# A change to a kernel

A Trainium2 kernel in raw Bass. Each change is traced through the code before it is run; then its result is given, and at the end why.

## The inputs

From the reference program:

~~~python
D_MODEL = 1024
BATCH = 1
SEQ = 1024
DEPTH = 1
DEC_BATCH = 1
DEC_SEQ = 64
PAST_LEN = 256
CHUNK = 64
Q_BLOCK = 128
MIX_WIDTH = D_MODEL
N_DIFF_HEADS = 4
DIFF_HEAD_DIM = 64
DIFF_WIDTH = N_DIFF_HEADS * 2 * DIFF_HEAD_DIM
N_DSA_HEADS = 8
N_DSA_KV_HEADS = 2
DSA_HEAD_DIM = 64
DSA_WIDTH = N_DSA_HEADS * DSA_HEAD_DIM
N_IDX_HEADS = 4
IDX_HEAD_DIM = 64
DSA_TOPK = 256
N_ATTN_HEADS = N_DIFF_HEADS + N_DSA_HEADS
NUM_BUCKETS = 32
MAX_DISTANCE = 256
D_FF = -(-8 * D_MODEL // (3 * 256)) * 256
IN_SIZES = (DIFF_WIDTH, DIFF_WIDTH, DIFF_WIDTH,
            DSA_WIDTH, N_DSA_KV_HEADS * DSA_HEAD_DIM, N_DSA_KV_HEADS * DSA_HEAD_DIM,
            N_IDX_HEADS * IDX_HEAD_DIM, IDX_HEAD_DIM, N_IDX_HEADS)
IN_WIDTH = sum(IN_SIZES)
RMS_EPS = 1e-6
NEG_INF = -1e30
kernel_name = "hymba_diffattn_dsa_streaming_step"
_drawn_inputs = setup_inputs
def setup_inputs(seed: int = 0) -> dict:
    key = jax.random.key(seed)
    ks = jax.random.split(key, 32)
    nrm = lambda k, s: jax.random.normal(k, s, dtype=jnp.float32)
    D = D_MODEL
    return {
        "x_prompt": nrm(ks[0], (BATCH, SEQ, D)),
        "x_sample": nrm(ks[1], (DEC_BATCH, DEC_SEQ, D)),
        "cache_diff_k": nrm(ks[2], (DEPTH, DEC_BATCH, PAST_LEN, N_DIFF_HEADS, 2 * DIFF_HEAD_DIM)),
        "cache_diff_v": nrm(ks[3], (DEPTH, DEC_BATCH, PAST_LEN, N_DIFF_HEADS, 2 * DIFF_HEAD_DIM)),
        "cache_dsa_k": nrm(ks[4], (DEPTH, DEC_BATCH, PAST_LEN, N_DSA_KV_HEADS, DSA_HEAD_DIM)),
        "cache_dsa_v": nrm(ks[5], (DEPTH, DEC_BATCH, PAST_LEN, N_DSA_KV_HEADS, DSA_HEAD_DIM)),
        "cache_dsa_kidx": nrm(ks[6], (DEPTH, DEC_BATCH, PAST_LEN, IDX_HEAD_DIM)),
        "c_prompt": nrm(ks[7], (BATCH, D)),
        "c_sample": nrm(ks[8], (DEC_BATCH, D)),
        "w_ada": nrm(ks[9], (DEPTH, D, 6 * D)) * (0.5 * D ** -0.5),
        "b_ada": nrm(ks[10], (DEPTH, 6 * D)) * 0.01,
        "g_pre_mix": 1.0 + 0.05 * nrm(ks[11], (DEPTH, D)),
        "g_post_mix": 1.0 + 0.05 * nrm(ks[12], (DEPTH, D)),
        "g_pre_ffn": 1.0 + 0.05 * nrm(ks[13], (DEPTH, D)),
        "g_post_ffn": 1.0 + 0.05 * nrm(ks[14], (DEPTH, D)),
        "w_in": nrm(ks[15], (DEPTH, D, IN_WIDTH)) * D ** -0.5,
        "lambda_q1": 0.1 * nrm(ks[16], (DEPTH, DIFF_HEAD_DIM)),
        "lambda_k1": 0.1 * nrm(ks[17], (DEPTH, DIFF_HEAD_DIM)),
        "lambda_q2": 0.1 * nrm(ks[18], (DEPTH, DIFF_HEAD_DIM)),
        "lambda_k2": 0.1 * nrm(ks[19], (DEPTH, DIFF_HEAD_DIM)),
        "g_subln": 1.0 + 0.05 * nrm(ks[20], (DEPTH, 2 * DIFF_HEAD_DIM)),
        "w_out": nrm(ks[21], (DEPTH, MIX_WIDTH, D)) * MIX_WIDTH ** -0.5,
        "w_gate_up": nrm(ks[22], (DEPTH, D, 2 * D_FF)) * D ** -0.5,
        "w_down": nrm(ks[23], (DEPTH, D_FF, D)) * D_FF ** -0.5,
        "rel_bias_table": 0.5 * nrm(ks[24], (NUM_BUCKETS, N_ATTN_HEADS)),
    }
def setup_inputs(seed=0):
    import zlib
    import numpy as np
    out = dict(_drawn_inputs(seed))
    spreads = {}
    factors = {'b_ada': 3.025,
     'g_post_mix': 3.801,
     'g_pre_ffn': 2.864,
     'g_post_ffn': 3.899,
     'g_subln': 4.458}
    for name, (base, spread) in spreads.items():
        noise = np.random.default_rng([zlib.crc32(name.encode()), seed]).standard_normal(out[name].shape)
        drawn = base * np.exp(spread * noise) if base else spread * noise
        out[name] = __import__('jax').numpy.asarray(drawn.astype(out[name].dtype))
    for name, factor in factors.items():
        out[name] = (out[name] * factor).astype(out[name].dtype)
    return out
~~~

## The kernel

This version passes the check below. Parts that the changes do not touch are left out, as marked.

~~~python
from contextlib import ExitStack
import math
import concourse.bass as bass
import numpy as np
from concourse import mybir
ALU = mybir.AluOpType
ACT = mybir.ActivationFunctionType
F32 = mybir.dt.float32
F32R = mybir.dt.float32r
BF16 = mybir.dt.bfloat16
ARENA = 207360
D = 1024
KB = D // 128
SEQ, DEC, PAST = 1024, 64, 256
TOK = SEQ + DEC
KEYS = SEQ + PAST + DEC
NT = 9
NH_D, NH_S, NH_I, DH = 4, 8, 4, 64
# ... lines 19 to 23 left out
SCALE = DH ** -0.5
# ... lines 25 to 31 stand in the diff
          ("dq", 2, 256, 128), ("dq", 3, 384, 128),
          ("sq", 0, 1536, 128), ("sq", 1, 1664, 128), ("sq", 2, 1792, 128), ("sq", 3, 1920, 128)]
NB = len(BLOCKS)
NATURAL = [b for b, blk in enumerate(BLOCKS) if blk[0] in ("ik", "dk", "sk", "sv", "dv")]
QBLOCKS = [b for b, blk in enumerate(BLOCKS) if blk[0] in ("dq", "sq")]
TOPK_TILES = list(range(2, NT))
# ... lines 38 to 40 left out
def rows_of(t):
    return 128 if t < 8 else DEC
# ... lines 43 to 50 left out
for _t in TOPK_TILES:
    WORK0[_t] = _o
    _o += nkeys(_t)
WORK_N = _o
# ... lines 55 to 62 stand in the diff
    return j % 4 if j < ADA_FIRST else j % 2
# ... lines 64 to 76 stand in the diff
    n = len(key_blocks(s // 8))
    return [("p", s, m, q) for m in range(2 if sparse(s) else 1) for q in range((n + 3) // 4)]
def prob_part(slot, part):
    if not 2 <= slot < NSTEPS + 2:
# ... lines 81 to 83 left out
def out_half(slot):
    t, half = divmod(slot - 11, 8)
    return (t, half) if 0 <= t < NT and half < 2 else None
# ... lines 87 to 103 stand in the diff
T_ORDER += [("cache", j) for j in range(3)]
for _b in range(NB):
    if _b - 1 in NATURAL:
        T_ORDER += [("nat", _b - 1, q) for q in range(3)]
# ... lines 108 to 125 left out
def build(nc, I, O):
    ctx = ExitStack()
    with ctx:
# ... lines 129 to 132 left out
        def sem(name):
            return ctx.enter_context(nc.semaphore(name))
# ... lines 135 to 140 left out
        modT = sb("modT", [128, 48, 2])
        scaleA = sb("scaleA", [128, 2, KB, 2])
# ... lines 143 to 146 left out
        lam = sb("lam", [128, 8])
# ... lines 148 to 152 left out
        base = [0]
        arena = ctx.enter_context(nc.sbuf_tensor("arena", [128, ARENA // 4], F32))
        A0 = arena_offset(nc, arena)
        def place(name, shape, dt, off):
            size = int(np.prod(shape[1:])) * (2 if dt == BF16 else 4)
            assert off + size <= ARENA, (name, off + size)
            t = nc.alloc_sbuf_tensor_at(name, shape, dt, offset=A0 + off)
            base[0] = off + size
            return t
        def then(name, shape, dt=F32):
            return place(name, shape, dt, (base[0] + 31) // 32 * 32)
# ... lines 164 to 181 left out
        nat = then("nat", [128, 2, NT, 128])
# ... lines 183 to 185 left out
        vt = place("vt", [128, 2, KB, 128], F32, late2 + 32)
        work_off = 4 * (NH_D * KEYS + 2 * KEYS)
        cachek = place("cachek", [128, 2, 704], F32, work_off)
        onehot = then("onehot", [BUCKETS, NREL])
# ... lines 190 to 195 stand in the diff
        wout = then("wout", [128, KB, D])
        oT = then("oT", [128, 2, KB, 128])
        qt = then("qt", [128, 2, 8, 128])
        keep = then("keep", [128, 2, 1024], BF16)
        msb = then("msb", [128, D])
        junk = then("junk", [128, D])
        xt = then("xt", [128, 2, D])
        gate1 = then("gate1", [128, 2, D])
# ... lines 204 to 210 left out
        mss = sb("mss", [128, 2, NT])
# ... lines 212 to 221 stand in the diff
        ah = then("ah", [128, 2, TOK], F32R)
# ... lines 223 to 233 stand in the diff
        YB = [T[0], T[1], PJ[0]]
# ... lines 235 to 237 left out
        x2_dram = nc.dram_tensor("x2_scratch", [TOK, D], F32, kind="Internal").ap()
# ... lines 239 to 241 left out
        lo2_ready = sem("lo2_ready")
        yacc_zero = sem("yacc_zero")
# ... lines 244 to 253 left out
        a_lo = sem("a_lo")
# ... lines 255 to 261 stand in the diff
        y_stored = sem("y_stored")
# ... lines 263 to 266 left out
        ld_xt = [sem(f"ld_xt{i}") for i in range(2)]
        ld_wout = sem("ld_wout")
        ld_gate1 = sem("ld_gate1")
        lam_ready = sem("lam_ready")
        qk_done = sem("qk_done")
        biased = sem("biased")
# ... lines 273 to 276 left out
        pv_done = sem("pv_done")
# ... lines 278 to 282 left out
        m_done = sem("m_done")
        m_out = sem("m_out")
        m_squared = sem("m_squared")
        m_rms = sem("m_rms")
        x2_ready = sem("x2_ready")
        x2_squared = sem("x2_squared")
        x2_rms = sem("x2_rms")
        x2_stored = sem("x2_stored")
# ... lines 291 to 298 left out
        vchain = sem("vchain")
# ... lines 300 to 305 stand in the diff
        x_squared = sem("x_squared")
        xn_ready = sem("xn_ready")
        rms_ready = sem("rms_ready")
        pchain = sem("pchain")
        hi_ready = sem("hi_ready")
        lo_ready = sem("lo_ready")
# ... lines 312 to 328 left out
        def t_wait_free(eng, key):
# ... lines 330 to 333 left out
        def t_wait_full(eng, key):
            g = T_INDEX[key]
            eng.wait_ge(t_filled[g % 2], g // 2 + 1)
            return T[g % 2]
        def t_wait_freed(eng, key):
            g = T_INDEX[key]
            eng.wait_ge(t_freed[g % 2], g // 2 + 1)
        def filled(key):
            return t_filled[T_INDEX[key] % 2]
        def freed(key):
            return t_freed[T_INDEX[key] % 2]
# ... lines 345 to 368 left out
        def y_rows(t):
            return slice(0, 128) if t < 8 else slice(64, 128)
        def y_cols(t):
            return slice(128 * t, 128 * t + 128) if t < 8 else slice(TOK - 128, TOK)
        def store_y(sp, t):
            sp.wait_ge(y_ready, t + 1)
            dst = O["y_p"][128 * t:128 * t + 128, :] if t < 8 else O["y_s"]
            sp.dma_start(dst, yacc[y_rows(t), t, :]).then_inc(y_stored, 16)
# ... lines 377 to 410 left out
        def _(sp):
# ... lines 412 to 512 left out
            for i in range(2):
                rows = slice(128 * i, 128 * i + 128)
                sp.dma_start(vsb[:, 8 + i, 0:512], I["c_dv"][rows].rearrange("p h e -> p (h e)")).then_inc(ld_vfix, 16)
# ... lines 516 to 519 left out
            sp.dma_start(wout[:, :, :], I["w_out"].rearrange("(k p) n -> p k n", p=128)).then_inc(ld_wout, 16)
            for g in range(2):
                sp.dma_start(gate1[:, g, :], g_dram[8 * g:8 * g + 8, :].rearrange("(a k) c -> a (k c)", a=1)
                             .broadcast_to([128, D])).then_inc(ld_gate1, 16)
            def store_x2(t):
                r = rows_of(t)
                sp.wait_ge(x2_ready, t + 1)
                sp.dma_start(x2_dram[128 * t:128 * t + r, :], msb[0:r, :]).then_inc(x2_stored, 16)
            for e in range(4, 12 * NT):
# ... lines 529 to 532 left out
                if j == 10 and t >= 1:
# ... lines 534 to 544 stand in the diff
            def load_gu(slot, j):
                for part in range(2):
                    sp.dma_start(graw[:, slot, :, 128 * part:128 * part + 128],
# ... lines 548 to 560 stand in the diff
                for slot in range(2):
# ... lines 562 to 566 left out
            sp.wait_ge(gu_done, 6 * FGROUPS)
            for part, rows in enumerate((slice(0, 128), slice(64, 128))):
                n = rows.stop - rows.start
                sp.dma_start(gate2[rows, part, :], g_dram[16 + 8 * part:24 + 8 * part, :]
# ... lines 571 to 582 stand in the diff
        def _(pool):
            pool.memset(ident[:, :], 0.0).then_inc(consts, 1)
            pool.wait_ge(consts, 1)
            pool.affine_select(out=ident[:, :], in_=ident[:, :], compare_op=ALU.not_equal, fill=1.0, base=0,
# ... lines 587 to 595 left out
            def rsqrt_mean(at, n, done, p0=0):
                r = at.shape[0]
                pool.tensor_scalar(at, at, 1.0 / n, EPS, ALU.mult, ALU.add).then_inc(pchain, 1)
                pchain_n[0] += 1
                pool.wait_ge(pchain, pchain_n[0])
                pool.tensor_tensor(at, at, minus_half[p0:p0 + r, :], ALU.pow).then_inc(done, 1)
# ... lines 602 to 609 left out
            for t in range(NT):
# ... lines 611 to 615 left out
                pool.tensor_tensor(hTl[:, :, c:c + r], vt[:, t % 2, :, 0:r], hTh[:, :, c:c + r].bitcast(F32),
                                   ALU.subtract).then_inc(lo_ready, 1)
                if t < 2:
# ... lines 619 to 624 stand in the diff
                    r, n = rows_of(s // 8), nkeys(s // 8)
                    pool.wait_ge(recip_done, s + 1)
                    pool.tensor_scalar(sc[0:r, s % 3, 1, 0:n], sc[0:r, s % 3, 1, 0:n],
                                       rlam[0:r, s % 4:s % 4 + 1], 1.0, ALU.mult, ALU.mult).then_inc(lam_scaled, 1)
                if 2 <= slot < NSTEPS + 2 and not sparse(slot - 2):
                    s = slot - 2
                    pool.wait_ge(o_squared, diff_count(s))
# ... lines 632 to 648 stand in the diff
                                   ALU.subtract).then_inc(g_lo, 1)
# ... lines 650 to 662 left out
            low_gu(0, 1)
# ... lines 664 to 678 stand in the diff
            nc.scalar.activation(csil[:, :, :], cols[:, 0:16].rearrange("p (g k) -> p k g", g=2), ACT.Silu
                                 ).then_inc(silu_done, 1)
            nc.scalar.activation(subln[:, :], cols[:, 96:97], ACT.Copy, scale=1.0 - LAM_INIT).then_inc(silu_done, 1)
# ... lines 682 to 689 left out
            def square(t):
                r = rows_of(t)
                act.wait_ge(ld_x[t % 2], 16 * (t // 2 + 1))
                if t:
# ... lines 694 to 701 stand in the diff
            def row_out(j):
# ... lines 703 to 707 left out
            def chunk_evac(b, c):
# ... lines 709 to 711 left out
                bank = PJ[i % 2]
# ... lines 713 to 724 left out
                else:
                    if kind in ("sk", "ik"):
                        for o, k, m in key_pieces(c0, n):
                            for half in range(2):
                                dst = slice(64 * half, 64 * half + 64)
# ... lines 730 to 771 left out
            def nat_out(b):
                s = nat_slot[b]
                w = BLOCKS[b][3]
                for q in range(3):
# ... lines 776 to 781 left out
                    if BLOCKS[b][0] == "ik":
                        nc.scalar.activation(iwn[0:r, 4 * q:4 * q + nt, :], view[:, :, 64:68], ACT.Copy,
                                             scale=NH_I ** -0.5)
                    nc.scalar.activation(nat[0:r, s, 4 * q:4 * q + nt, 0:e], view[:, :, 0:e], ACT.Copy
                                         ).then_inc(freed(("nat", b, q)), 1)
# ... lines 787 to 805 left out
                    row_out(j)
# ... lines 807 to 812 stand in the diff
                        if T_INDEX[key] % 2 == 0:
                            prob_out(act, *key[1:], act_copy)
                if slot < NSTEPS:
                    _, _, r, n = step(slot)
                    for m in range(2):
                        act.wait_ge(biased, 2 * slot + m + 1)
                        p = sc[0:r, slot % 3, m, 0:n]
                        nc.scalar.activation(p, p, ACT.Exp, scale=-1.0, bias=nmax[0:r, slot % 4, m:m + 1],
                                             accum_out=rsum[0:r, slot % 4, m:m + 1]).then_inc(exp_done, 1)
                if 3 <= slot < NSTEPS + 3 and T_INDEX[("o", slot - 3)] % 2 == 0:
# ... lines 823 to 852 stand in the diff
            high_gu(0, 1)
            high_gu(1, 1)
            def ffn_act(g, more):
                act.wait_ge(y_added, YBANKS + 18 * g)
                for slot in range(2):
                    act.wait_ge(ld_d[slot], 16 * g + 16)
                    act_copy(dh[:, slot, :], draw[:, slot, :]).then_inc(d_hi, 1)
                def high_hidden(u):
# ... lines 861 to 863 left out
                    act_copy(ah[:, slot, c0:c0 + n], hv[:, u % 2, 0:n]).then_inc(a_hi, 1)
# ... lines 865 to 886 left out
        def _(dve):
            chain = [0]
            def link(ins):
                chain[0] += 1
                ins.then_inc(vchain, 1)
                dve.wait_ge(vchain, chain[0])
            bank = t_wait_full(dve, ("params",))
            nc.vector.tensor_copy(cols[:, :], bank[:, 0:97]).then_inc(freed(("params",)), 1)
# ... lines 895 to 899 left out
            def stats(t):
                r = rows_of(t)
                dve.wait_ge(rms_ready, t + 1)
                if t >= 2:
                    t_wait_full(dve, ("x", t - 2, 1))
                nc.vector.tensor_scalar(xn[0:r, t % 2, :], xin[0:r, t % 2, :], stat[0:r, t:t + 1], None, ALU.mult
                                        ).then_inc(xn_ready, 1)
            def modulate(t):
# ... lines 908 to 921 stand in the diff
            dve.wait_ge(ada_cols, ADA_FIRST)
            link(nc.vector.tensor_tensor(modT[:, 0:16, :], PJ[1][:, 0:32].rearrange("p (j g) -> p j g", g=2),
                                         cols[:, 48:64].rearrange("p (j a) -> p j a", a=1).broadcast_to([128, 16, 2]),
                                         ALU.add))
            link(nc.vector.scalar_tensor_tensor(
# ... lines 927 to 939 stand in the diff
# ... lines 940 to 950 left out
                if t < 8:
                    dve.wait_ge(score_acc, NH_I * (t - 1))
                    link(nc.vector.memset(work[0:64, o + n - 64:o + n], NEG))
            def topk_round(t):
                r, n, o = rows_of(t), nkeys(t), WORK0[t]
# ... lines 956 to 966 stand in the diff
                                         ALU.add))
            link(nc.vector.scalar_tensor_tensor(
                out=scaleA[:, 1, :, :], in0=modT[:, 32:40, :], scalar=1.0,
                in1=cols[:, 24:32].rearrange("p (j a) -> p j a", a=1).broadcast_to([128, KB, 2]),
                op0=ALU.add, op1=ALU.mult))
            for i, (m0, c0) in enumerate(((16, 32), (40, 40))):
                link(nc.vector.tensor_tensor(
# ... lines 974 to 985 stand in the diff
                    t, _, r, n = step(s)
                    dve.wait_ge(exp_done, 2 * s + 2)
                    link(nc.vector.reciprocal(rinv[0:r, s % 4, :], rsum[0:r, s % 4, :]))
                    if sparse(s):
                        nc.vector.tensor_copy(rlam[0:r, s % 4:s % 4 + 1], rinv[0:r, s % 4, 0:1]).then_inc(recip_done, 1)
                    else:
                        nc.vector.tensor_tensor(rlam[0:r, s % 4:s % 4 + 1], rinv[0:r, s % 4, 1:2], lam[0:r, 5:6],
                                                ALU.mult).then_inc(recip_done, 1)
                if 3 <= slot < NSTEPS + 3 and not sparse(slot - 3):
# ... lines 995 to 997 left out
                    nc.vector.tensor_scalar(ob[0:r, s % 2, :], ob[0:r, s % 2, :], oss[0:r, s % 2:s % 2 + 1], None,
                                            ALU.mult).then_inc(o_ready, 1)
# ... lines 1000 to 1016 left out
                if 1 <= slot <= NSTEPS and not sparse(slot - 1):
# ... lines 1018 to 1020 left out
                    nc.vector.scalar_tensor_tensor(out=sc[0:r, s % 3, 0, 0:n], in0=sc[0:r, s % 3, 0, 0:n],
                                                   scalar=rinv[0:r, s % 4, 0:1], in1=sc[0:r, s % 3, 1, 0:n],
                                                   op0=ALU.mult, op1=ALU.subtract).then_inc(combined, 1)
                if 2 <= slot < NSTEPS + 2:
                    s = slot - 2
                    t, i, r, _ = step(s)
                    dve.wait_ge(pv_done, s + 1)
                    if s >= 2:
                        t_wait_full(dve, ("o", s - 2))
# ... lines 1030 to 1035 left out
                    else:
                        nc.vector.tensor_copy(ob[0:r, s % 2, :], PJ[0][0:r, 0:128]).then_inc(o_read, 1)
# ... lines 1038 to 1040 left out
                        nc.vector.tensor_tensor_reduce(out=obj[0:r, :], in0=ob[0:r, s % 2, :],
                                                       in1=ob[0:r, s % 2, :], scale=1.0, scalar=0.0, op0=ALU.mult,
                                                       op1=ALU.add, accum_out=oss[0:r, s % 2:s % 2 + 1]
                                                       ).then_inc(o_squared, 1)
                if 3 <= slot < NSTEPS + 3 and T_INDEX[("o", slot - 3)] % 2 == 1:
                    head_out(dve, slot - 3, lambda out, in_, scale: nc.vector.tensor_copy(out, in_) if scale is None
# ... lines 1047 to 1061 stand in the diff
                t = tile_at(slot + 2, 4)
                if t is not None and t >= 2:
                    r, n, o = rows_of(t), nkeys(t), WORK0[t]
                    if t >= 4:
                        dve.wait_ge(qk_done, 16 * (t - 1))
                    nc.vector.tensor_scalar(keep[0:r, t % 2, 0:n], work[0:r, o:o + n], LOW / 2, NEG, ALU.is_gt,
                                            ALU.mult).then_inc(keep_ready, 1)
            def scale2(t):
                r = rows_of(t)
                dve.wait_ge(ld_x2[t % 2], 16 * (t // 2 + 1))
# ... lines 1072 to 1130 stand in the diff
            pe.wait_ge(ld_params, 16 * len(PARAM_ROWS))
            bank = t_wait_free(pe, ("params",))
            pe.transpose(bank[:, 0:97], prow[:, :], ident[0:97, 0:97]).then_inc(filled(("params",)), 1)
# ... lines 1134 to 1148 left out
            def transpose_x(t):
                r = rows_of(t)
                pe.wait_ge(xn_ready, t + 1)
                for half in range(2):
                    bank = t_wait_free(pe, ("x", t, half))
# ... lines 1154 to 1244 left out
            def transpose_probs(key):
# ... lines 1246 to 1251 left out
                bank = t_wait_free(pe, key)
                for j, (o, w) in enumerate(key_blocks(t)[4 * q:4 * q + 4]):
                    last = pe.transpose(bank[0:w, 128 * j:128 * j + r], sc[0:r, s % 3, m, o:o + w], ident[0:r, 0:r])
                last.then_inc(filled(key), 1)
            def scores(s, m):
# ... lines 1257 to 1263 left out
                if s >= 1:
                    pe.wait_ge(biased, 2 * (s - 1) + m + 1)
                keys = skD[part, (i - 4) // 2, :] if sparse(s) else kT[part, i, :]
                masked = t < 8 or sparse(s)
                for o in range(0, n, 512):
# ... lines 1269 to 1274 left out
                                         start=False, stop=True)
# ... lines 1276 to 1281 stand in the diff
                        transpose_probs(key)
                    if slot < NSTEPS:
                        scores(slot, m)
                if 3 <= slot < NSTEPS + 3:
# ... lines 1286 to 1291 left out
                    bank = t_wait_free(pe, ("o", s))
                    pe.transpose(bank[:, 0:r], ob[0:r, s % 2, :], ident[0:r, 0:r]).then_inc(filled(("o", s)), 1)
                if 2 <= slot < NSTEPS + 2:
# ... lines 1295 to 1297 left out
                    for key in prob_groups(s):
                        t_wait_freed(pe, key)
# ... lines 1300 to 1305 left out
                    for m in range(2 if sparse(s) else 1):
                        out = PJ[0][0:r, 64 * m:64 * m + 64] if sparse(s) else PJ[0][0:r, 0:128]
                        c, e = (512 + 64 * ((i - 4) // 2), 64) if sparse(s) else (128 * i, 128)
                        for j, (o, w) in enumerate(blocks):
                            vt_ = j if t < 8 else 8 + j
                            last = pe.matmul(out, aT[0:w, m, j, 0:r], vsb[0:w, vt_, c:c + e],
# ... lines 1312 to 1329 stand in the diff
                for half in range(2):
                    bank = t_wait_free(pe, ("f", t, half))
                    for j in range(4):
                        k = 4 * half + j
# ... lines 1334 to 1343 stand in the diff
                    c0, n = CHUNKS[c]
# ... lines 1345 to 1392 left out
def kernel(**inputs):
# ... lines 1394 to 1396 left out
    arrays, I, O = {}, {}, {}
    for name, arg, shape in INPUTS:
        arrays["in_" + name] = np.ascontiguousarray(inputs[arg]).reshape(shape)
        I[name] = nc.dram_tensor("in_" + name, shape, F32, kind="ExternalInput").ap()
    arrays["in_onehot"] = bias_row_onehot()
    I["onehot"] = nc.dram_tensor("in_onehot", (BUCKETS, NREL), F32, kind="ExternalInput").ap()
    for name, shape, _ in OUTPUTS:
        O[name] = nc.dram_tensor("out_" + name, shape, F32, kind="ExternalOutput").ap()
# ... lines 1405 to 1407 left out
~~~

## The check

Each version is built for the chip and then run in the instruction-level simulator with its race detector on. The run must end, and the outputs must be finite and agree with the reference within bounds. A version can fail by a data race, a semaphore race, a deadlock, NaN or inf, wrong values, a read of memory that it has not written, or a refusal by the build. The simulator fills memory that was never written with NaN and refuses most reads of bytes that still belong to an earlier tile.

## Change 1, to the kernel above

~~~diff
--- before.py
+++ after.py
@@ -25,7 +25,7 @@
 BUCKETS, MAXD = 32, 256
 NREL = 1152
 CHUNKS = [(0, 352), (352, 352), (704, 384)]
-BLOCKS = [("iq", 0, 2304, 128), ("iq", 1, 2432, 128), ("ik", 0, 2560, 68),
+BLOCKS = [("iq", 0, 2304, 128), ("ik", 0, 2560, 68), ("iq", 1, 2432, 128),
           ("dk", 0, 512, 128), ("sk", 0, 2048, 128), ("dk", 1, 640, 128), ("sv", 0, 2176, 128),
           ("dk", 2, 768, 128), ("dv", 0, 1024, 128), ("dk", 3, 896, 128), ("dv", 1, 1152, 128),
           ("dq", 0, 0, 128), ("dv", 2, 1280, 128), ("dq", 1, 128, 128), ("dv", 3, 1408, 128),
@@ -55,8 +55,8 @@
 def rounds_of(t):
     return min(256, SEQ // 4) // 8 if t < 8 else min(256, (PAST + DEC) // 4) // 8
 def dots_tile(b):
-    t = b - 2
-    return t if b >= 4 and t < NT else None
+    t = b - 1
+    return t if b >= 3 and t < NT else None
 def ada_after(b):
     return [ADA_FIRST + 2 * (b - 11), ADA_FIRST + 2 * (b - 11) + 1] if 11 <= b < 19 else []
 def ada_slot(j):
@@ -64,13 +64,16 @@
 def ada_turn(j):
     same = [i for i in range(j) if ada_slot(i) == ada_slot(j)]
     return len(same) + 1, (same[-1] if same else None)
+LAST = NT - 1
+TAIL_OUT = {1: 0, 2: 1}
+TAIL_RESIDUAL, TAIL_SQUARE, TAIL_RMS, TAIL_STORE = 3, 4, 5, 6
 EARLY = {5: 0, 8: 1}
 FGROUPS = FF // 256
 YBANKS = 3
 PAIRS = 2
 NSTEPS = 8 * NT
-SLOTS = NSTEPS + 7
-TOPK_P = 6
+SLOTS = NSTEPS + 3
+P_ROUNDS = 125
 def sparse(s):
     return s % 8 >= 4
 def prob_groups(s):
@@ -87,17 +90,19 @@
 def tile_at(slot, lag):
     t, rest = divmod(slot - lag, 8)
     return t if 0 <= t < NT and rest == 0 else None
+def p_rounds(t):
+    return max(0, min(rounds_of(t), P_ROUNDS - sum(rounds_of(u) for u in TOPK_TILES if u < t)))
 def topk_rounds_at(slot):
     out = []
     first = 0
     for t in TOPK_TILES:
-        if t > TOPK_P:
-            n, last = rounds_of(t), 8 * t - 1
-            per = -(-n // (last - first))
-            k = per * (slot - first)
+        done, n = p_rounds(t), rounds_of(t)
+        if done < n:
+            per = -(-(n - done) // (8 * t - 1 - first))
+            k = done + per * (slot - first)
             if 0 <= slot - first and k < n:
                 out.append((t, k, min(n, k + per)))
-            first += -(-n // per)
+            first += -(-(n - done) // per)
     return out
 T_ORDER = [("params",)]
 T_ORDER += [("x", t, half) for t in range(NT) for half in range(2)]
@@ -190,6 +195,7 @@
         rrow = then("rrow", [12, NREL])
         tab = then("tab", [BUCKETS, 12])
         vsb = place("vsb", [128, 11, 640], F32, shared_end)
+        ering_off = (base[0] + 31) // 32 * 32
         ering = then("ering", [128, 4, 1024])
         sc = then("sc", [128, 3, 2, 1024])
         aT = then("aT", [128, 2, 8, 128])
@@ -212,10 +218,10 @@
         h2h = place("h2h", [128, KB, TOK], F32R, 0)
         h2l = then("h2l", [128, KB, TOK], F32R)
         yacc = then("yacc", [128, NT, D])
+        yacc_end = base[0]
         graw = then("graw", [128, 2, KB, 256])
         gh = then("gh", [128, 2, KB, 256], F32R)
         gl = then("gl", [128, 2, KB, 256], F32R)
-        front = base[0]
         draw = then("draw", [128, 2, D])
         dh = then("dh", [128, 2, D], F32R)
         dl = then("dl", [128, 2, D], F32R)
@@ -223,11 +229,12 @@
         al = then("al", [128, 2, TOK], F32R)
         sg = then("sg", [128, 2, 384])
         hv = then("hv", [128, 2, 384])
-        x2in = place("x2in", [128, 2, D], F32, front)
+        x2in = place("x2in", [128, 2, D], F32, ering_off)
         x2n = then("x2n", [128, 2, D])
         v2 = then("v2", [128, 2, KB, 128])
+        assert base[0] <= yacc_end
         gate2 = place("gate2", [128, 2, D], F32, 0)
-        x2r = then("x2r", [128, 2, D])
+        x2r = then("x2r", [128, NT, D])
         S = [ps(f"S{m}", 1024) for m in range(2)]
         T = [ps(f"T{m}", 512) for m in range(2)]
         PJ = [ps(f"PJ{m}", 512) for m in range(2)]
@@ -255,7 +262,8 @@
         y_done = sem("y_done")
         y_added = sem("y_added")
         ld_gate2 = sem("ld_gate2")
-        ld_x2r = [sem(f"ld_x2r{i}") for i in range(2)]
+        ld_x2r = [sem(f"ld_x2r{i}") for i in range(NT)]
+        y_scaled = sem("y_scaled")
         y_squared = sem("y_squared")
         y_rms = sem("y_rms")
         y_ready = sem("y_ready")
@@ -300,6 +308,7 @@
         t_filled = [sem(f"t_filled{i}") for i in range(2)]
         t_freed = [sem(f"t_freed{i}") for i in range(2)]
         silu_done = sem("silu_done")
+        mod_ready = sem("mod_ready")
         ada_used = sem("ada_used")
         ada_out = sem("ada_out")
         ada_cols = sem("ada_cols")
@@ -534,11 +543,10 @@
                     store_x2(t - 1)
                     if t < NT - 1:
                         load_rows(t + 1)
-            store_x2(NT - 1)
-            sp.wait_ge(x2_stored, 16 * NT)
             w_gate_up = I["w_gu"].rearrange("(k p) n -> p k n", p=128)
             def load_x2(t):
                 r = rows_of(t)
+                sp.wait_ge(x2_stored, 16 * (t + 1))
                 if t >= 2:
                     sp.wait_ge(x2n_ready, t - 1)
                 sp.dma_start(x2in[0:r, t % 2, :], x2_dram[128 * t:128 * t + r, :]).then_inc(ld_x2[t % 2], 16)
@@ -548,13 +556,16 @@
                                  w_gate_up[:, :, bass.ds(FF * part + 128 * j, 128)]).then_inc(ld_g[slot], 16)
             def load_down(slot, j):
                 sp.dma_start(draw[:, slot, :], I["w_down"][bass.ds(128 * j, 128), :]).then_inc(ld_d[slot], 16)
+            sp.wait_ge(biased, 2 * NSTEPS)
             load_x2(0)
             load_x2(1)
+            sp.wait_ge(pv_done, NSTEPS)
             load_gu(0, 0)
             load_gu(1, 1)
             for t in range(2, NT):
+                if t == TAIL_STORE:
+                    store_x2(NT - 1)
                 load_x2(t)
-            sp.wait_ge(lo2_ready, NT)
             load_down(0, 0)
             load_down(1, 1)
             with sp.Fori(0, FGROUPS - 1) as g:
@@ -571,12 +582,9 @@
                              .rearrange("(a k) c -> a (k c)", a=1).broadcast_to([n, D])).then_inc(ld_gate2, 16)
             for t in range(NT):
                 rows = y_rows(t)
-                if t >= 2:
-                    sp.wait_ge(y_ready, t - 1)
-                sp.dma_start(x2r[rows, t % 2, :], x2_dram[128 * t:128 * t + rows_of(t), :]
-                             ).then_inc(ld_x2r[t % 2], 16)
-                if t >= 1:
-                    store_y(sp, t - 1)
+                sp.dma_start(x2r[rows, t, :], x2_dram[128 * t:128 * t + rows_of(t), :]).then_inc(ld_x2r[t], 16)
+            for t in range(NT - 1):
+                store_y(sp, t)
             store_y(sp, NT - 1)
             sp.wait_ge(y_stored, 16 * NT)
         @block.gpsimd
@@ -619,6 +627,12 @@
                     low_w(t)
             for b in range(2, NB):
                 low_w(b)
+            def rms_m(t):
+                pool.wait_ge(m_squared, t + 1)
+                rsqrt_mean(mss[0:rows_of(t), 0, t:t + 1], D, m_rms)
+            def rms_x2(t):
+                pool.wait_ge(x2_squared, t + 1)
+                rsqrt_mean(mss[0:rows_of(t), 1, t:t + 1], D, x2_rms)
             for slot in range(SLOTS):
                 if 1 <= slot <= NSTEPS and not sparse(slot - 1):
                     s = slot - 1
@@ -632,17 +646,19 @@
                     rsqrt_mean(oss[0:rows_of(s // 8), s % 2:s % 2 + 1], 128, o_rms)
                 t = tile_at(slot, 12)
                 if t is not None:
-                    pool.wait_ge(m_squared, t + 1)
-                    rsqrt_mean(mss[0:rows_of(t), 0, t:t + 1], D, m_rms)
+                    rms_m(t)
                 t = tile_at(slot, 14)
                 if t is not None:
-                    pool.wait_ge(x2_squared, t + 1)
-                    rsqrt_mean(mss[0:rows_of(t), 1, t:t + 1], D, x2_rms)
+                    rms_x2(t)
             for t in range(NT):
                 r, c = rows_of(t), 128 * t
                 pool.wait_ge(hi2_ready, t + 1)
                 pool.tensor_tensor(h2l[:, :, c:c + r], v2[:, t % 2, :, 0:r], h2h[:, :, c:c + r].bitcast(F32),
                                    ALU.subtract).then_inc(lo2_ready, 1)
+                if t == max(TAIL_OUT):
+                    rms_m(LAST)
+                if t == TAIL_RMS:
+                    rms_x2(LAST)
             def low_gu(slot, count):
                 pool.wait_ge(g_hi, count)
                 pool.tensor_tensor(gl[:, slot, :, :], graw[:, slot, :, :], gh[:, slot, :, :].bitcast(F32),
@@ -664,15 +680,28 @@
             low_gu(1, 2)
             pool.memset(spare[:, 0:1], 0.0).then_inc(a_lo, 1)
             pool.memset(spare[:, 1:2], 0.0).then_inc(a_lo, 1)
+            pool.wait_ge(lo2_ready, NT)
             pool.memset(yacc[:, :, :], 0.0).then_inc(yacc_zero, 1)
             with pool.Fori(0, FGROUPS - 1) as g:
                 ffn_pool(g, True)
             ffn_pool(FGROUPS - 1, False)
+            def add_residual(t):
+                rows = y_rows(t)
+                pool.wait_ge(y_scaled, t + 1)
+                pool.wait_ge(ld_x2r[t], 16)
+                pool.tensor_tensor(yacc[rows, t, :], yacc[rows, t, :], x2r[rows, t, :], ALU.add).then_inc(y_ready, 1)
             for t in range(NT):
                 pool.wait_ge(y_squared, t + 1)
                 if t == NT - 1:
                     pool.wait_ge(y_rms, t)
+                    pool.wait_ge(y_ready, t - 1)
                 rsqrt_mean(mss[y_rows(t), 0, t:t + 1], D, y_rms, y_rows(t).start)
+                if t == NT - 1:
+                    pool.wait_ge(y_rms, NT)
+                if t:
+                    add_residual(t - 1)
+            pool.wait_ge(y_ready, NT - 1)
+            add_residual(NT - 1)
         @block.scalar
         def _(act):
             t_wait_freed(act, ("params",))
@@ -694,8 +723,22 @@
                     act.wait_ge(x_squared, t)
                 nc.scalar.activation(S[1][0:r, :], xin[0:r, t % 2, :], ACT.Square, accum_out=stat[0:r, t:t + 1]
                                      ).then_inc(x_squared, 1)
+            def modulate_half(key, dst, norm, t):
+                g, r = int(t == 8), rows_of(t)
+                bank = t_wait_full(act, key)
+                for j in range(4):
+                    k = 4 + j
+                    last = nc.scalar.activation(dst[:, t % 2, k, 0:r], bank[:, 128 * j:128 * j + r], ACT.Identity,
+                                                scale=scaleA[:, norm, k, g:g + 1],
+                                                bias=modT[:, 24 * norm + k, g:g + 1])
+                last.then_inc(freed(key), 1)
             def high_part(t):
                 r, c = rows_of(t), 128 * t
+                if t == 0:
+                    act.wait_ge(mod_ready, 1)
+                if t >= 2:
+                    act.wait_ge(lo_ready, t - 1)
+                modulate_half(("x", t, 1), vt, 0, t)
                 for half in range(2):
                     t_wait_freed(act, ("x", t, half))
                 nc.scalar.activation(hTh[:, :, c:c + r], vt[:, t % 2, :, 0:r], ACT.Copy).then_inc(hi_ready, 1)
@@ -807,6 +850,24 @@
             act.wait_ge(lam_ready, 1)
             nc.scalar.activation(lam[:, 2:4], lam[:, 0:2], ACT.Exp).then_inc(lam_ready, 1)
             act_copy = lambda out, in_, **kw: nc.scalar.activation(out, in_, ACT.Copy, **kw)
+            def out_out(t, half):
+                r = rows_of(t)
+                act.wait_ge(m_done, 2 * t + half + 1)
+                if half == 0 and t:
+                    act.wait_ge(x2_stored, 16 * t)
+                act_copy(msb[0:r, 512 * half:512 * half + 512], PJ[1][0:r, :]).then_inc(m_out, 1)
+                if half:
+                    act.wait_ge(m_out, 2 * t + 2)
+                    if t:
+                        act.wait_ge(x2_squared, t)
+                    nc.scalar.activation(junk[0:r, :], msb[0:r, :], ACT.Square, accum_out=mss[0:r, 0, t:t + 1]
+                                         ).then_inc(m_squared, 1)
+            def square_x2(t):
+                r = rows_of(t)
+                act.wait_ge(x2_ready, t + 1)
+                act.wait_ge(m_squared, t + 1)
+                nc.scalar.activation(junk[0:r, :], msb[0:r, :], ACT.Square, accum_out=mss[0:r, 1, t:t + 1]
+                                     ).then_inc(x2_squared, 1)
             for slot in range(SLOTS):
                 for part in range(2):
                     for key in prob_part(slot, part):
@@ -823,30 +884,22 @@
                     head_out(act, slot - 3, lambda out, in_, scale: nc.scalar.activation(
                         out, in_, ACT.Copy, **({} if scale is None else {"scale": scale})))
                 if out_half(slot):
-                    t, half = out_half(slot)
-                    r = rows_of(t)
-                    act.wait_ge(m_done, 2 * t + half + 1)
-                    if half == 0 and t:
-                        act.wait_ge(x2_stored, 16 * t)
-                    act_copy(msb[0:r, 512 * half:512 * half + 512], PJ[1][0:r, :]).then_inc(m_out, 1)
-                    if half:
-                        act.wait_ge(m_out, 2 * t + 2)
-                        if t:
-                            act.wait_ge(x2_squared, t)
-                        nc.scalar.activation(junk[0:r, :], msb[0:r, :], ACT.Square, accum_out=mss[0:r, 0, t:t + 1]
-                                             ).then_inc(m_squared, 1)
+                    out_out(*out_half(slot))
                 t = tile_at(slot, 14)
                 if t is not None:
-                    r = rows_of(t)
-                    act.wait_ge(x2_ready, t + 1)
-                    act.wait_ge(m_squared, t + 1)
-                    nc.scalar.activation(junk[0:r, :], msb[0:r, :], ACT.Square, accum_out=mss[0:r, 1, t:t + 1]
-                                         ).then_inc(x2_squared, 1)
+                    square_x2(t)
             for t in range(NT):
                 r, c = rows_of(t), 128 * t
+                if t >= 2:
+                    act.wait_ge(lo2_ready, t - 1)
+                modulate_half(("f", t, 1), v2, 1, t)
                 for half in range(2):
                     t_wait_freed(act, ("f", t, half))
                 act_copy(h2h[:, :, c:c + r], v2[:, t % 2, :, 0:r]).then_inc(hi2_ready, 1)
+                if t in TAIL_OUT:
+                    out_out(LAST, TAIL_OUT[t])
+                if t == TAIL_SQUARE:
+                    square_x2(LAST)
             def high_gu(slot, load):
                 act.wait_ge(ld_g[slot], 32 * load)
                 act_copy(gh[:, slot, :, :], graw[:, slot, :, :]).then_inc(g_hi, 1)
@@ -908,14 +961,12 @@
                 g, r = int(t == 8), rows_of(t)
                 if t >= 2:
                     dve.wait_ge(lo_ready, t - 1)
-                for half in range(2):
-                    bank = t_wait_full(dve, ("x", t, half))
-                    for j in range(4):
-                        k = 4 * half + j
-                        last = nc.vector.tensor_scalar(vt[:, t % 2, k, 0:r], bank[:, 128 * j:128 * j + r],
-                                                       scaleA[:, 0, k, g:g + 1], modT[:, k, g:g + 1],
-                                                       ALU.mult, ALU.add)
-                    last.then_inc(freed(("x", t, half)), 1)
+                bank = t_wait_full(dve, ("x", t, 0))
+                for k in range(4):
+                    last = nc.vector.tensor_scalar(vt[:, t % 2, k, 0:r], bank[:, 128 * k:128 * k + r],
+                                                   scaleA[:, 0, k, g:g + 1], modT[:, k, g:g + 1],
+                                                   ALU.mult, ALU.add)
+                last.then_inc(freed(("x", t, 0)), 1)
             dve.wait_ge(freed(("params",)), 1)
             stats(0)
             stats(1)
@@ -927,13 +978,14 @@
                 out=scaleA[:, 0, :, :], in0=modT[:, 8:16, :], scalar=1.0,
                 in1=cols[:, 16:24].rearrange("p (j a) -> p j a", a=1).broadcast_to([128, KB, 2]),
                 op0=ALU.add, op1=ALU.mult))
+            nc.vector.tensor_copy(lam[:, 6:7], lam[:, 0:1]).then_inc(mod_ready, 1)
             for t in range(NT):
                 if t >= 1 and t + 1 < NT:
                     stats(t + 1)
                 modulate(t)
             nc.vector.tensor_copy(lam[:, 4:5], lam[:, 0:1]).then_inc(lam_ready, 1)
             for q in range(3):
-                t_wait_freed(dve, ("nat", 2, q))
+                t_wait_freed(dve, ("nat", 1, q))
             for t in TOPK_TILES:
                 r, n, o = rows_of(t), nkeys(t), WORK0[t]
                 for hh in range(NH_I):
@@ -956,11 +1008,9 @@
                 link(nc.vector.max(top8[0:r, :], work[0:r, o:o + n]))
                 link(nc.vector.match_replace(out=work[0:r, o:o + n], in_to_replace=top8[0:r, :],
                                              in_values=work[0:r, o:o + n], imm_value=LOW))
-            def topk(t):
-                for k in range(rounds_of(t)):
+            for t in TOPK_TILES:
+                for k in range(p_rounds(t)):
                     topk_round(t)
-            for t in range(2, TOPK_P):
-                topk(t)
             dve.wait_ge(ada_cols, N_ADA)
             link(nc.vector.tensor_tensor(modT[:, 16:48, :], S[1][:, 0:64].rearrange("p (j g) -> p j g", g=2),
                                          cols[:, 64:96].rearrange("p (j a) -> p j a", a=1).broadcast_to([128, 32, 2]),
@@ -974,12 +1024,20 @@
                     gates[:, i, :, :].rearrange("p g k -> p k g"), modT[:, m0:m0 + 8, :],
                     cols[:, c0:c0 + 8].rearrange("p (j a) -> p j a", a=1).broadcast_to([128, KB, 2]), ALU.mult))
             nc.vector.tensor_copy(lam[:, 7:8], gates[:, 0, 0, 0:1]).then_inc(gates_ready, 1)
-            topk(TOPK_P)
             bank = t_wait_full(dve, ("gates",))
             nc.vector.tensor_copy(gaterow[:, :], bank[0:32, 0:128]).then_inc(freed(("gates",)), 1)
             dve.wait_ge(lam_ready, 2)
             link(nc.vector.scalar_tensor_tensor(out=lam[:, 5:6], in0=lam[:, 2:3], scalar=LAM_INIT, in1=lam[:, 3:4],
                                                 op0=ALU.add, op1=ALU.subtract))
+            def residual(t):
+                r, g = rows_of(t), int(t == 8)
+                dve.wait_ge(m_rms, t + 1)
+                if t == 0:
+                    dve.wait_ge(ld_gate1, 32)
+                link(nc.vector.scalar_tensor_tensor(out=msb[0:r, :], in0=msb[0:r, :], scalar=mss[0:r, 0, t:t + 1],
+                                                    in1=gate1[0:r, g, :], op0=ALU.mult, op1=ALU.mult))
+                dve.wait_ge(ld_xt[t % 2], 16 * (t // 2 + 1))
+                nc.vector.tensor_tensor(msb[0:r, :], msb[0:r, :], xt[0:r, t % 2, :], ALU.add).then_inc(x2_ready, 1)
             for slot in range(SLOTS):
                 if 1 <= slot <= NSTEPS:
                     s = slot - 1
@@ -1047,15 +1105,7 @@
                              else nc.vector.tensor_scalar(out, in_, scale, None, ALU.mult))
                 t = tile_at(slot, 13)
                 if t is not None:
-                    r, g = rows_of(t), int(t == 8)
-                    dve.wait_ge(m_rms, t + 1)
-                    if t == 0:
-                        dve.wait_ge(ld_gate1, 32)
-                    link(nc.vector.scalar_tensor_tensor(out=msb[0:r, :], in0=msb[0:r, :], scalar=mss[0:r, 0, t:t + 1],
-                                                        in1=gate1[0:r, g, :], op0=ALU.mult, op1=ALU.mult))
-                    dve.wait_ge(ld_xt[t % 2], 16 * (t // 2 + 1))
-                    nc.vector.tensor_tensor(msb[0:r, :], msb[0:r, :], xt[0:r, t % 2, :], ALU.add
-                                            ).then_inc(x2_ready, 1)
+                    residual(t)
                 for t, k0, k1 in topk_rounds_at(slot):
                     for k in range(k0, k1):
                         topk_round(t)
@@ -1072,59 +1122,57 @@
                 if t >= 2:
                     for half in range(2):
                         t_wait_full(dve, ("f", t - 2, half))
-                else:
-                    dve.wait_ge(x2_rms, NT)
+                dve.wait_ge(x2_rms, t + 1)
                 nc.vector.tensor_scalar(x2n[0:r, t % 2, :], x2in[0:r, t % 2, :], mss[0:r, 1, t:t + 1], None, ALU.mult
                                         ).then_inc(x2n_ready, 1)
             def modulate2(t):
                 g, r = int(t == 8), rows_of(t)
                 if t >= 2:
                     dve.wait_ge(lo2_ready, t - 1)
-                for half in range(2):
-                    bank = t_wait_full(dve, ("f", t, half))
-                    for j in range(4):
-                        k = 4 * half + j
-                        last = nc.vector.tensor_scalar(v2[:, t % 2, k, 0:r], bank[:, 128 * j:128 * j + r],
-                                                       scaleA[:, 1, k, g:g + 1], modT[:, 24 + k, g:g + 1],
-                                                       ALU.mult, ALU.add)
-                    last.then_inc(freed(("f", t, half)), 1)
+                bank = t_wait_full(dve, ("f", t, 0))
+                for k in range(4):
+                    last = nc.vector.tensor_scalar(v2[:, t % 2, k, 0:r], bank[:, 128 * k:128 * k + r],
+                                                   scaleA[:, 1, k, g:g + 1], modT[:, 24 + k, g:g + 1],
+                                                   ALU.mult, ALU.add)
+                last.then_inc(freed(("f", t, 0)), 1)
             scale2(0)
-            scale2(1)
             for t in range(NT):
+                if t + 1 < NT:
+                    scale2(t + 1)
                 modulate2(t)
-                if t + 2 < NT:
-                    scale2(t + 2)
+                if t == TAIL_RESIDUAL:
+                    residual(LAST)
             nc.vector.memset(top8[:, 0:1], 0.0).then_inc(hv_ready, 1)
             nc.vector.memset(top8[:, 1:2], 0.0).then_inc(hv_ready, 1)
             for i in range(YBANKS):
                 nc.vector.memset(top8[:, 2 + i:3 + i], 0.0).then_inc(y_added, 1)
-            dve.wait_ge(yacc_zero, 1)
-            def ffn_dve(g):
+            def finish(t):
+                rows, g = y_rows(t), int(t == 8)
+                dve.wait_ge(y_rms, t + 1)
+                if t == 0:
+                    dve.wait_ge(ld_gate2, 32)
+                nc.vector.scalar_tensor_tensor(out=yacc[rows, t, :], in0=yacc[rows, t, :],
+                                               scalar=mss[rows, 0, t:t + 1], in1=gate2[rows, g, :],
+                                               op0=ALU.mult, op1=ALU.mult).then_inc(y_scaled, 1)
+            def ffn_dve(g, last):
                 for u in range(6):
                     n = CHUNKS[u % 3][1]
                     dve.wait_ge(silu_out, 6 * g + u + 1)
                     dve.wait_ge(a_lo, 6 * g + u + 1)
                     nc.vector.tensor_tensor(hv[:, u % 2, 0:n], sg[:, u % 2, 0:n], S[u % 2][:, 512:512 + n], ALU.mult
                                             ).then_inc(hv_ready, 1)
+                dve.wait_ge(yacc_zero, 1)
                 for u in range(18):
                     t, half = divmod(u, 2)
                     dve.wait_ge(y_done, 18 * g + u + 1)
                     at = yacc[:, t, 512 * half:512 * half + 512]
                     nc.vector.tensor_tensor(at, at, YB[u % 3][:, :], ALU.add).then_inc(y_added, 1)
+                    if last and half and t:
+                        finish(t - 1)
             with dve.Fori(0, FGROUPS - 1) as g:
-                ffn_dve(g)
-            ffn_dve(FGROUPS - 1)
-            for t in range(NT):
-                rows, g = y_rows(t), int(t == 8)
-                dve.wait_ge(y_rms, t + 1)
-                if t == 0:
-                    dve.wait_ge(ld_gate2, 32)
-                link(nc.vector.scalar_tensor_tensor(out=yacc[rows, t, :], in0=yacc[rows, t, :],
-                                                    scalar=mss[rows, 0, t:t + 1], in1=gate2[rows, g, :],
-                                                    op0=ALU.mult, op1=ALU.mult))
-                dve.wait_ge(ld_x2r[t % 2], 16 * (t // 2 + 1))
-                nc.vector.tensor_tensor(yacc[rows, t, :], yacc[rows, t, :], x2r[rows, t % 2, :], ALU.add
-                                        ).then_inc(y_ready, 1)
+                ffn_dve(g, False)
+            ffn_dve(FGROUPS - 1, True)
+            finish(NT - 1)
         @block.tensor
         def _(pe):
             pe.wait_ge(consts, 2)
@@ -1276,6 +1324,18 @@
                     elif tail:
                         last = pe.matmul(S[m][0:r, n - 128:n], identb[:, :], maskb[:, :], start=False, stop=True)
                 last.then_inc(qk_done, 1)
+            def out_projection(t, half):
+                r = rows_of(t)
+                if t == 0 and half == 0:
+                    pe.wait_ge(ld_wout, 16)
+                if 2 * t + half:
+                    pe.wait_ge(m_out, 2 * t + half)
+                for i in range(8 * t, 8 * t + 8):
+                    t_wait_freed(pe, ("o", i))
+                for k in range(KB):
+                    last = pe.matmul(PJ[1][0:r, :], oT[:, t % 2, k, 0:r], wout[:, k, 512 * half:512 * half + 512],
+                                     start=(k == 0), stop=(k == KB - 1))
+                last.then_inc(m_done, 1)
             for slot in range(SLOTS):
                 for m in range(2):
                     for key in prob_part(slot, m):
@@ -1312,18 +1372,7 @@
                                              start=(j == 0), stop=(j == len(blocks) - 1))
                     last.then_inc(pv_done, 1)
                 if out_half(slot):
-                    t, half = out_half(slot)
-                    r = rows_of(t)
-                    if t == 0 and half == 0:
-                        pe.wait_ge(ld_wout, 16)
-                    if 2 * t + half:
-                        pe.wait_ge(m_out, 2 * t + half)
-                    for i in range(8 * t, 8 * t + 8):
-                        t_wait_freed(pe, ("o", i))
-                    for k in range(KB):
-                        last = pe.matmul(PJ[1][0:r, :], oT[:, t % 2, k, 0:r], wout[:, k, 512 * half:512 * half + 512],
-                                         start=(k == 0), stop=(k == KB - 1))
-                    last.then_inc(m_done, 1)
+                    out_projection(*out_half(slot))
             for t in range(NT):
                 r = rows_of(t)
                 pe.wait_ge(x2n_ready, t + 1)
@@ -1334,10 +1383,9 @@
                         last = pe.transpose(bank[:, 128 * j:128 * j + r], x2n[0:r, t % 2, 128 * k:128 * k + 128],
                                             ident[0:r, 0:r])
                     last.then_inc(filled(("f", t, half)), 1)
-            for half in range(2):
-                t_wait_freed(pe, ("f", NT - 1, half))
+                if t in TAIL_OUT:
+                    out_projection(LAST, TAIL_OUT[t])
             pe.wait_ge(lo2_ready, NT)
-            pe.wait_ge(yacc_zero, 1)
             def ffn_pe(g):
                 for u in range(6):
                     slot, c = divmod(u, 3)
~~~

### Trace

1. The hunks, in order.
- BLOCKS: `ik` moves from index 2 to 1, `iq` 1 to index 2. `dots_tile` becomes `b - 1` for `b >= 3`.
- Constants: LAST and the TAIL_ schedule; SLOTS becomes NSTEPS + 3 = 75; P_ROUNDS = 125 with `p_rounds` and a new `topk_rounds_at`.
- Placement: `x2in`, `x2n`, `v2` go to `ering_off`; `x2r` grows to [128, NT, D].
- Semaphores: nine `ld_x2r`, `y_scaled`, `mod_ready`.
- SP: per-tile `x2_stored` waits, waits on `biased` and `pv_done`, later `store_x2(NT - 1)`, all `x2r` loads at once.
- Pool: `rms_m`, `rms_x2` in the tail, `lo2_ready` wait before the yacc memset, `add_residual`.
- Act: `modulate_half`, `out_out`, `square_x2`, tail calls.
- DVE: half modulations, split top-k, `residual`, `finish`.
- PE: `out_projection`, tail calls, two waits dropped.

2. Block order. `dots_tile(3)` is 2, so tiles 2..8 go with b = 3..9. Both `iq` blocks and `ik` have indices 0..2, so they precede b = 3. DVE now waits `t_wait_freed(dve, ("nat", 1, q))`; block 1 is `ik`, and T_ORDER makes its nat keys at `_b = 2`. Question: are block 2's evacuations complete when dots at b = 3 read them? Evacuation uses `bank = PJ[i % 2]`. If `i` counts chunks, chunk 10 of block 3 reuses the bank of chunk 8 of block 2, which would order those two chunks, but not by itself the dots. The PE lines for dots are left out; nothing printed contradicts the order.

3. Top-k counts. `rounds_of` is 32 for t = 2..7 and 10 for t = 8. `p_rounds` gives 32, 32, 32, 29, 0, 0, 0, in all 125. In slots: tile 5 has 3 left, per = 1, slots 0..2. Tile 6: ceil(32/44) = 1, slots 3..34. Tile 7: ceil(32/20) = 2, slots 35..50. Tile 8: ceil(10/12) = 1, slots 51..60. `keep` comes from `tile_at(slot + 2, 4)`, slot 8t + 2: 42, 50, 58, 66. Every tile finishes before its keep.

4. First-norm modulation on Act. It reads `scaleA` and `modT` after `act.wait_ge(mod_ready, 1)`, incremented by a DVE copy that follows the linked scaleA write. It writes `vt[:, t % 2, 4:8]`; reuse is guarded by `act.wait_ge(lo_ready, t - 1)`. The other half stays on DVE in the other T bank, since the two halves of one tile have consecutive T indices. Identity with per-partition scale and bias is legal on ScalarE, which the Trainium skill says computes func(scale·in + bias) and can read PSUM. Does Act freeing half 1 close a cycle? PE needs it for ("x", t+1, 1), and Act frees it in `high_part(t)` before it needs t + 1. The old version also blocked there on DVE after `ada_cols`. No cycle.

5. Addresses. `h2h` is 8·1088·4 = 34816 bytes, so h2h, h2l end at 69632 and yacc at 106496. work_off = 32256 and work is 4544·4 = 18176 bytes, which suggests shared_end = 50432; vsb (28160) then ends at 78592, the likely `ering_off`. x2in and x2n take 16384 bytes, all of ering, to 94976; v2 takes `sc[:, 0]` to 103168. The assert `base[0] <= yacc_end` holds, and h2h/h2l are not touched. The definition of shared_end is left out. Without the three, the second-phase chain still ends at hv, 203776, below 207360.

6. Who still uses those bytes? x2in: SP waits `biased` 144, the last bias step, after which ering has no reader in the printed lines. x2n: `scale2(0)` waits on that load. v2: `modulate2` and `modulate_half` wait for an "f" fill, which PE issues after all probability transposes; matmuls complete in program order by the Trainium skill (TensorE). graw, 106496..122880, covers sc 1, 2 and part of aT: SP waits `pv_done` 72. The yacc memset covers x2in, x2n, v2: Pool waits `lo2_ready` 9, which follows hi2_ready and all reads of v2, hence of x2n and x2in.

7. Larger overlaps. gh/gl cover wout: Act reaches `high_gu` after `out_out(8, 1)` with m_done 18. draw covers wout and oT, and SP's `lo2_ready` wait is gone. But `store_x2(8)` precedes it and waits x2_ready 9, behind m_squared 9 and m_done 18. ah covers msb: `load_x2(8)` waits x2_stored 144, and `scale2(8)` and the last "f" fill follow it. Closed.

8. Tail deadlock walk. t = 0: DVE `scale2(1)`, `modulate2(0)`. PE after f,1 issues projection (8, 0): m_out 16 and all ("o", i) freed by slot 74. Act at t = 1 copies it: x2_stored 128 comes from SP's earlier loop. PE after f,2 needs m_out 17, given by Act at t = 1. Act at t = 2 squares; Pool at t = 2 does `rms_m`. DVE at t = 3 has already issued `scale2(4)`, then `residual(8)`. Act at t = 4 squares x2; Pool at t = 5 gives x2_rms 9. SP stores at t = 6, after `load_x2(5)`, which needs only x2n_ready 4. `scale2(6)` at DVE t = 5 needs load 6, after that store; x2_ready 9 came at DVE t = 3. `scale2(8)` at DVE t = 7 needs x2_rms 9. No cycle.

9. Slots removed. For t = 8, out_half is slots 75 and 76, lags 12..14 are 76..78: exactly those moved. For t = 7 the last is 70, inside. head_out at slot 74 is the last inside 75.

10. Feed-forward and T banks. PE drops the wait for f,8 freed; `lo2_ready` 9 implies it, since Act waits both halves freed before hi2_ready 9. PE never touches yacc; DVE now waits `yacc_zero` before its first yacc add. hv and sg lie beyond yacc.

11. The end. `finish(t - 1)` runs inside the last group after u = 2t + 1 and waits y_rms t, which needs y_squared t from Act. Question: can Act square tile 0 before the group's last y_added? Those Act lines are left out; a wait for the total would hang at `finish(0)`, a per-tile wait would not. Pool consumes y_squared per tile, which fits the latter. Given that, Pool t = 1: rsqrt 1, then `add_residual(0)` on y_scaled 1. Pool t = 8: y_ready is 7 = t - 1; rsqrt 9; `add_residual(7)` needs y_scaled 8, from finish(7) after u = 17. finish(8) needs y_rms 9; `add_residual(8)` follows. All met.

12. x2r is 36864 bytes from 8192 to 45056, inside h2h/h2l, loaded after `gu_done` 66. Each load has its own semaphore. Tile 8 uses rows 64..127 for both Pool inputs and the output, in SBUF, legal for GpSimd. Pool's cross-core order at t = 8 is covered by waits on y_rms and y_ready, as the Trainium skill demands.

13. Weighing. No printed line gives a fault. The riskiest new access is x2in/x2n/v2 inside ering and sc, closed by `sp.wait_ge(biased, 2 * NSTEPS)`, the "f" fills and `pool.wait_ge(lo2_ready, NT)`. Residual risks are the unseen Act squares behind `finish` (a hang) and the unseen dots waits (a race). The forecast is a pass.

Verdict before the run: it passes the check (chance of passing: 77 in 100).

### Result

The version passed the check.

## Why change 1 passed

A near version failed with a data race:

~~~text
RaceCondition: Serialization hazard (Pool instruction with Q7 core 4 reading SBUF partitions 64-79 then Pool instruction with Q7 core 0 reading SBUF partitions 64-79): the earlier instruction is Pool instruction #348 and engine Pool is only synchronized with Pool instructions through #347 when the current instruction issues; two Q7 cores both reading, or both writing, the same 16 SBUF partitions at the same time can corrupt data and hang the Pool engine (seen on trn2 hardware). Make the Pool engine wait for the earlier instruction's completion before it issues the current one.
Earlier instruction:
[cut]
~~~

From that version to this one:

~~~diff
--- before.py
+++ after.py
@@ -695,7 +695,11 @@
                 if t == NT - 1:
                     pool.wait_ge(y_rms, t)
+                    pool.wait_ge(y_ready, t - 1)
                 rsqrt_mean(mss[y_rows(t), 0, t:t + 1], D, y_rms, y_rows(t).start)
+                if t == NT - 1:
+                    pool.wait_ge(y_rms, NT)
                 if t:
                     add_residual(t - 1)
+            pool.wait_ge(y_ready, NT - 1)
             add_residual(NT - 1)
         @block.scalar
~~~

The riskiest place is the Pool tail, where operands change start partition. Tiles 0 to 7 use rows 0 to 127 and tile 8 uses rows 64 to 127. Partitions 64 to 79 therefore belong to core 4 in `add_residual(0)` to `add_residual(7)`, and to core 0 in the tile 8 `rsqrt_mean` and `add_residual(8)`.

The rule comes from the message: two Q7 cores must not both read, or both write, the same 16 partitions without a completion wait between. The page's Pool warning covers reading what another core wrote.

In the near version `pool.wait_ge(y_rms, t)` at t = 8 covers everything through tile 7's pow, but `add_residual(6)` follows that pow. It is likely #348, the pow #347, and the current instruction tile 8's first `tensor_scalar`.

The passing version adds `pool.wait_ge(y_ready, t - 1)`, value 7, the count after `add_residual(6)`. `pool.wait_ge(y_rms, NT)` separates tile 8's pow from `add_residual(7)`; `finish(7)` waits only for `y_rms` 8, so `y_scaled` does not. `pool.wait_ge(y_ready, NT - 1)`, value 8, separates `add_residual(7)` from `add_residual(8)`. No run of a version lacking just one of the three waits is shown. Before the change DVE did this addition, so `y_rms` alone sufficed.

On a chip. No chip run of this version is shown, and a pass in the simulator leaves that open.

The trace in hindsight. The forecast was right. Step 12 holds the deciding point in one line, with step 11's counts (`y_ready` 7, `y_rms` 9), but neither works out which core serves partitions 64 to 79, and step 13 ranks `x2in`/`x2n`/`v2` as riskiest instead.

Step 12, "as the Trainium skill demands": the page demands a wait for a read of partitions another core wrote; the same-partition read hazard comes from the message. Step 8, "needs only x2n_ready 4": `load_x2(5)` also waits `x2_stored` 96, already met at 128.

Step 2 took on trust that left-out lines order dots, step 5 inferred shared_end, and step 11 assumed a per-tile wait in the left-out Act squares. The pass settles the race doubt and the hang doubt in the simulator.

To carry over. When work moves to Pool and consecutive instructions start at different partitions, work out which Q7 core serves each 16-partition group in each, and check for a completion wait wherever the core changes, even if both only read.
